# A change to a kernel

A Trainium2 kernel in raw Bass. Each change is traced through the code before it is run; then its result is given, and at the end why.

## The inputs

From the reference program:

~~~python
D_MODEL = 1024
BATCH = 1
SEQ = 256
DEPTH = 1
MIX_WIDTH = 256
CONV_K = 3
GMLP_GROUPS = 4
GMLP_CHUNK = 128
HEAD_DIM = 64
SB_HEADS = MIX_WIDTH // HEAD_DIM
FOX_HEADS = MIX_WIDTH // HEAD_DIM
Q_BLOCK = 128
N_BRANCH = 4
FFN_HIDDEN = -(-8 * D_MODEL // (3 * 256)) * 256
EPS = 1e-6
IN_SPLIT_SIZES = (MIX_WIDTH, MIX_WIDTH, MIX_WIDTH, 2 * MIX_WIDTH, MIX_WIDTH, MIX_WIDTH, MIX_WIDTH,
                  MIX_WIDTH, MIX_WIDTH, MIX_WIDTH, FOX_HEADS, N_BRANCH * D_MODEL)
N_IN = sum(IN_SPLIT_SIZES)
GRID_W = 64
CTX_LEN = 256
N_HEADS = 8
HEAD_DIM_2 = D_MODEL // 16
QK_W = N_HEADS * 2 * HEAD_DIM_2
V_W = N_HEADS * 2 * HEAD_DIM_2
ATTN_SCALE = HEAD_DIM_2 ** -0.5
ROT_FREQS = HEAD_DIM_2 // 4
ROPE_BASE = 10000.0
LAMBDA_STD = 0.1
F_GROUPS = 4
F_GROUP_DIM = D_MODEL // 8
F_W = F_GROUPS * F_GROUP_DIM
Q_OFF = 0
K_OFF = Q_OFF + QK_W
V_OFF = K_OFF + QK_W
F_OFF = V_OFF + V_W
GA_OFF = F_OFF + F_W
GF_OFF = GA_OFF + D_MODEL
PROJ_W = GF_OFF + D_MODEL
N_GROUPS = 4
def setup_inputs(seed=0):
    out = dict(first_inputs(seed))
    for name, value in second_inputs(seed + 1).items():
        if name != "x":
            out[name + "_2"] = value
    return out
def setup_inputs(seed=0):
    import zlib
    import numpy as np
    out = dict(_drawn_inputs(seed))
    spreads = {}
    factors = {'gmlp_ln_g': 5.027,
     'gmlp_ln_b': 8.0,
     'fox_q_norm_g': 7.164,
     'fox_k_norm_g': 6.886,
     'b_mod_2': 3.91,
     'norm1_g_2': 8.0,
     'norm2_g_2': 7.775,
     'lam_q1_2': 64.0,
     'lam_k1_2': 64.0,
     'lam_q2_2': 6.037,
     'lam_k2_2': 5.57,
     'subln_g_2': 8.0,
     'b_router_group_2': 8.0,
     'b_router_expert_2': 8.0,
     'final_g_2': 8.15}
    for name, (base, spread) in spreads.items():
        noise = np.random.default_rng([zlib.crc32(name.encode()), seed]).standard_normal(out[name].shape)
        drawn = base * np.exp(spread * noise) if base else spread * noise
        out[name] = __import__('jax').numpy.asarray(drawn.astype(out[name].dtype))
    for name, factor in factors.items():
        out[name] = (out[name] * factor).astype(out[name].dtype)
    return out
~~~

## The kernel

This version passes the check below. Parts that the changes do not touch are left out, as marked.

~~~python
from contextlib import ExitStack
import numpy as np
import concourse.bass as bass
from concourse import mybir
F32 = mybir.dt.float32
F32R = mybir.dt.float32r
ALU = mybir.AluOpType
ACT = mybir.ActivationFunctionType
AX = mybir.AxisListType
P = 128
D = 1024
SEQ = 256
KT = D // P
TT = SEQ // P
MIX = 256
# ... lines 16 to 19 left out
HD = 64
HEADS2 = 8
# ... lines 22 to 26 left out
EPS = 1e-6
NEG = -1e30
COL = 512
# ... lines 30 to 70 left out
    at, start = {}, 0
    for name, a in parts.items():
        at[name] = (start, a.shape[1])
        start += a.shape[1]
    return np.concatenate(list(parts.values()), 1).astype(np.float32), at
TABLES, TABLE_AT = shape_tables()
# ... lines 77 to 83 stand in the diff
    def cols(w, start, n=COL):
        return w[:, start:start + n].rearrange("(k p) n -> p k n", p=P)
    w_in, w_ffn, w_in2, w_mod = a["w_in"][0], a["w_ffn_in"][0], a["w_in_2"][0], a["w_mod_2"][0]
    out = [("in", cols(w_in, s, min(COL, GATE_RAW - s))) for s in W_IN_STARTS]
    out += [("gate", cols(w_in, GATE_RAW + COL * i)) for i in range(8)]
    wb = a["w_branch"][0].rearrange("n c d -> (n c) d")
    out += [("branch", cols(wb, COL * h)) for h in range(2)]
    out += [("out1", cols(a["w_out"][0], COL * h)) for h in range(2)]
    wo = a["w_ffn_out"][0]
    def ffn(kind, i):
# ... lines 94 to 96 left out
        return kind, cols(w_ffn, COL * i + (FFN if kind == "ffn_u" else 0), n)
    mod = [("mod_T", cols(w_mod, D * part + COL * h)) for part in (0, 1, 3, 4) for h in range(2)]
# ... lines 99 to 105 left out
    for name, start, n in (("q", Q_OFF, 2), ("k", K_OFF, 2), ("v", V_OFF, 2), ("f", F_OFF, 1), ("g2", GA_OFF, 4)):
        out += [(name, cols(w_in2, start + COL * i)) for i in range(n)]
    out.append(("fo", a["w_four_out_2"][0].rearrange("(k p) n -> p k n", p=P)))
    out.append(("mod_g1", cols(w_mod, 2 * D)))
    out += [("ao", cols(a["w_attn_out_2"][0], COL * h)) for h in range(2)]
    out.append(("mod_g1", cols(w_mod, 2 * D + COL)))
    out += [("out2", cols(a["w_out_2"][0], COL * h)) for h in range(2)]
    out += [("mod_g2", cols(w_mod, 5 * D + COL * h)) for h in range(2)]
    gate, up, down = (a[f"w_exp_{n}_2"][0] for n in ("gate", "up", "down"))
    out.append(("eg", cols(gate[0], 0)))
    for e in range(NEXP):
        out.append(("eu", cols(up[e], 0)))
        if e + 1 < NEXP:
            out.append(("eg", cols(gate[e + 1], 0)))
# ... lines 120 to 123 left out
    for c, (name, src) in enumerate(chunks):
# ... lines 125 to 149 left out
def block_pair_kernel(nc, a, out):
    chunks = plan_chunks(a)
    pieces, units, units_of = plan_units(chunks)
    index = {}
# ... lines 154 to 157 left out
    with ctx:
        def sb(name, shape, dt=F32):
            return ctx.enter_context(nc.sbuf_tensor(name, shape, dt))
        sems = {}
        def sem(name):
            if name not in sems:
                sems[name] = ctx.enter_context(nc.semaphore(name))
            return sems[name]
        ring = sb("ring", [P, RING * SLOT])
        tables = sb("tables_sb", [P, RESIDENT])
        x = sb("x_sb", [P, TT, D])
        w_hi = sb("w_hi", [P, UNITS * UNIT], F32R)
        w_lo = sb("w_lo", [P, UNITS * UNIT], F32R)
        acts = sb("acts", [P, 10240], F32R)
        arena = sb("arena", [P, 19456])
# ... lines 173 to 179 stand in the diff
        modT = sb("modT", [P, 4, KT, 2])
        silu_c = sb("silu_c", [P, KT, 2])
        crowded = sb("crowded", [1, 1], mybir.dt.int32)
        half_root = sb("half_root", [P, 16])
        st = sb("st", [P, 416])
        PG = ctx.enter_context(nc.psum_tensor("gemm_ps", [P, 4, 512], F32))
        PM = ctx.enter_context(nc.psum_tensor("mix_ps", [P, 4, 512], F32))
# ... lines 187 to 200 left out
        def feat(name, j=0):
            s, _ = ROWS[name]
            return feat_cols[:, s + j:s + j + 1]
# ... lines 204 to 212 left out
        FQK = at(10248, TT, 512)
# ... lines 214 to 223 left out
        TMP = at(14872, TT, COL)
# ... lines 225 to 230 left out
        V2 = at(6144, 4, D)
        SG2 = at(10240, TT, 2 * D)
        O = at(14336, TT, D)
        FN = at(14336, TT, COL)
        DT = at(15360, 2, 512)
        PP = at(16384, 2, 2, 512)
        RAW = at(16384, 2, 2, SEQ)
        ROT = at(17408, 2, 2, SEQ)
        AA = at(18432, 2, 512)
# ... lines 240 to 244 left out
        Y = at(2048, TT, D)
        XN3 = at(4096, TT, D)
        G2 = at(6144, D)
        JUNK3 = at(0, D)
        TF2 = at(8192, KT, SEQ)
# ... lines 250 to 267 left out
        four = acts[:, 8192:10240].rearrange("p (h k q) -> p h k q", h=2, k=4)
# ... lines 269 to 276 left out
        ds = st[:, 160:208]
# ... lines 278 to 295 left out
        def after(u, n=3):
            v = split_units[min(units[u]["split"] + n, len(split_units) - 1)]
            late = units_of[index["mod_g2"][0]][0]
            return min(v, late) if u < late else v
        def make_hi(act, u):
# ... lines 301 to 304 left out
            nc.scalar.activation(part(w_hi, u), raw_unit(u), ACT.Copy).then_inc(hi_made, 1)
# ... lines 306 to 309 left out
        step = {}
        n_steps = 0
        for name, n in (("in", 6), ("gate", 8), ("branch", 8), ("out1", 2), ("ffn", 20),
                        ("q", 2), ("k", 4), ("v", 4), ("f", 1), ("g2", 4),
# ... lines 314 to 322 left out
        made = [sem("pair0_made"), sem("pair1_made")]
        freed = [sem("pair0_freed"), sem("pair1_freed")]
        def pair_wait(eng, p, bank):
            eng.wait_ge(made[p % 2], 2 * (p // 2) + 1 + bank)
        def pair_free_wait(eng, p):
            if p >= 2:
# ... lines 329 to 334 stand in the diff
        NORM = {"x1": 0, "x2": 1, "ctx": 2, "x3": 3, "x4": 4, "last": 5}
        squares = sem("squares")
        SIDE = {}
        for g in range(GROUPS):
            e = PER_GROUP * g
            if g >= 1:
# ... lines 341 to 354 left out
        def last_product(i):
            def of_step(p):
                return made[p % 2], 2 * (p // 2) + 2
# ... lines 358 to 363 left out
            if name in ("eg", "eu"):
                p = step["exp"] + c
                return made[p % 2], 2 * (p // 2) + (1 if name == "eg" else 2)
            steps = {"branch": step["branch"] + 4 * c + 3, "k": step["k"] + 2 * c + 1, "v": step["v"] + 2 * c + 1,
                     "fo": step["y"] + 1, "ao": step["y"] + 3 + c,
# ... lines 369 to 379 left out
        def whole_chunk(half, k=KT):
# ... lines 381 to 383 left out
        def _(sp):
# ... lines 385 to 394 left out
            for i, q in enumerate(pieces):
# ... lines 396 to 401 left out
                src = chunks[q["chunk"]][1][:, q["k0"]:q["k0"] + q["ks"], :]
                sp.dma_start(raw(i), src).then_inc(landed[i % RING], 16)
# ... lines 404 to 415 left out
            for t in range(TT):
                sp.wait_ge(sem("out_ready"), t + 1)
                sp.dma_start(out[0, t * P:(t + 1) * P, :], XN3[:, t, :]).then_inc(sem("out_sent"), 16)
            sp.wait_ge(sem("out_sent"), 16 * TT)
        @block.gpsimd
        def _(pool):
            def load(dst, src, name, n=16):
                pool.dma_start(dst, src).then_inc(sem(name), n)
# ... lines 424 to 435 left out
            norm_roots("x1")
            load(lnw[:, 0, :], a["gmlp_ln_g"].partition_broadcast(P), "small")
            load(lnw[:, 1, :], a["gmlp_ln_b"].partition_broadcast(P), "small")
            load(qk_g[:, 0, :], a["fox_q_norm_g"].partition_broadcast(P), "small")
            load(qk_g[:, 1, :], a["fox_k_norm_g"].partition_broadcast(P), "small")
            for g in range(4):
# ... lines 442 to 448 stand in the diff
            load(rb[:, 4:20], a["b_router_expert_2"].partition_broadcast(P), "small2")
            at_unit = [0]
            def lo_up_to(u):
                while at_unit[0] <= u:
                    if units[at_unit[0]]["maker"] == "pool":
                        make_lo(pool, at_unit[0])
                    at_unit[0] += 1
            def end_of(name, c=-1):
                return units_of[index[name][c]][-1]
            lo_up_to(end_of("in", 2) + 3)
            root(gm[:, 2:4])
            lo_up_to(end_of("in", 4) + 3)
            root(fs[:, 40:56])
            lo_up_to(end_of("out1"))
            norm_roots("x2")
            pool.wait_ge(squares, 2 * NORM["x2"] + 2)
            load(CTX, a["ctx_2"][0].rearrange("(t p) d -> p t d", p=P), "ctx_in")
            norm_roots("ctx")
# ... lines 467 to 475 stand in the diff
            load(FINAL, a["final_g_2"].rearrange("(o n) -> o n", o=1).partition_broadcast(P), "late_in")
            load(wr[:, :, 0:4], a["w_router_group_2"][0].rearrange("(k p) n -> p k n", p=P), "late_in")
            load(wr[:, :, 4:20], a["w_router_expert_2"][0].rearrange("(k p) n -> p k n", p=P), "late_in")
            load(IOTA, a["tables"][:, RESIDENT:RESIDENT + WINDOWS * P], "late_in")
            lo_up_to(end_of("out2"))
            norm_roots("x4")
            lo_up_to(len(units) - 1)
            norm_roots("last")
        @block.tensor
        def _(pe):
# ... lines 486 to 488 left out
            def turn(name, src):
                j = TURN[name]
                pe.wait_ge(rows_ready, TT * (j + 1))
                for b in range(4):
                    for k in (2 * b, 2 * b + 1):
                        for t in range(TT):
                            last = nc.tensor.transpose(bank_of(j, k)[:, t * P:(t + 1) * P], src[:, t, k * P:(k + 1) * P], ident)
# ... lines 496 to 500 left out
            def product(c, outs, first=True, final=True, after_unit=()):
                for n, u in enumerate(units_of[c]):
                    product_unit(u, outs, first, final)
                    if n < len(after_unit):
                        after_unit[n]()
            def product_unit(u, outs, first, final):
                unit = units[u]
                if second_half and unit["k0"] + unit["ks"] > 4 and chunks[unit["chunk"]][0] != "fo":
                    pe.wait_ge(cols_dve, max(second_half))
                    second_half.clear()
                pe.wait_ge(hi_made, unit["split"] + 1)
                pe.wait_ge(lo_made[unit["maker"]], unit["lo"] + 1)
                hi, lo = part(w_hi, u), part(w_lo, u)
                at_end = u == units_of[unit["chunk"]][-1]
                for dst, kind, x_of, sel, opens, (s, n) in outs:
                    for j in range(unit["ks"]):
                        k = unit["k0"] + j
                        a_, b_ = first and k == 0 and opens, final and at_end and j == unit["ks"] - 1
                        xh, xl, wh, wl = x_of(0, k), x_of(1, k), hi[:, j, sel], lo[:, j, sel]
                        if kind == "rows":
                            mm(dst, xh, wh, start=a_, stop=False, skip_group_check=True)
                            mm(dst, xh, wl, start=False, stop=False, skip_group_check=True)
                            last = mm(dst, xl, wh, start=False, stop=b_, skip_group_check=True)
                        else:
                            mm(dst, wh, xh, start=a_, stop=False, skip_group_check=True)
                            mm(dst, wh, xl, start=False, stop=False, skip_group_check=True)
                            last = mm(dst, wl, xh, start=False, stop=b_, skip_group_check=True)
                    if at_end and n:
                        last.then_inc(s, n)
                if not at_end:
                    last.then_inc(sem("unit_used"), 1)
            def tokens(r, t, k0=0, src=None):
                v = place[:, r] if src is None else src
                return lambda h, k: v[:, h, k0 + k, t * P:(t + 1) * P]
            def rows(p, x_of, n=COL):
# ... lines 536 to 551 left out
            for c in range(2):
                pair_free_wait(pe, step["in"] + c)
# ... lines 554 to 561 left out
            pair_free_wait(pe, p)
            product(i + 2, half_rows(p, 0, halves[0]) + half_cols(p, 1, MIX))
            p = step["in"] + 3
            pair_free_wait(pe, p)
            product(i + 3, half_cols(p, 0, 0) + half_rows(p, 1, halves[1]))
            for c in (4, 5):
                pair_free_wait(pe, step["in"] + c)
# ... lines 569 to 643 left out
            for c in range(8):
                pair_free_wait(pe, step["gate"] + c)
# ... lines 646 to 649 left out
            for half in range(2):
                c = index["branch"][half]
                for u in units_of[c]:
# ... lines 653 to 655 left out
                    pair_free_wait(pe, p)
# ... lines 657 to 659 left out
                    for t in range(TT):
# ... lines 661 to 665 left out
                        last.then_inc(made[p % 2], 1)
            turn("merged", XN)
            cols_ready("merged")
            for half in range(2):
                pair_free_wait(pe, step["out1"] + half)
# ... lines 671 to 676 left out
            def modulation(c):
                p = mod_step(c)
                pair_free_wait(pe, p)
# ... lines 680 to 683 left out
                last.then_inc(made[p % 2], 2)
# ... lines 685 to 689 left out
            def up(chunk, p, r):
                pair_free_wait(pe, p)
# ... lines 692 to 710 left out
            for c in range(2):
                pair_free_wait(pe, step["q"] + c)
# ... lines 713 to 722 left out
            for c in range(2):
                p = step["k"] + 2 * c
                pair_free_wait(pe, p)
                pair_free_wait(pe, p + 1)
                product(index["k"][c], [(bank(p + m // 2, m % 2), "cols", lambda h, k: place[:, :, h, k, :],
                                         slice(m * P, (m + 1) * P), True, (made[(p + m // 2) % 2], 1)) for m in range(4)],
                        after_unit=pieces_between(2 + 2 * c))
            for c in range(2):
                p = step["v"] + 2 * c
                pair_free_wait(pe, p)
                pair_free_wait(pe, p + 1)
                product(index["v"][c], [(bank(p + t // 2, t % 2), "rows", tokens(t // 2, t % 2), slice(0, COL), True,
                                         (made[(p + t // 2) % 2], 1)) for t in range(4)],
                        after_unit=pieces_between(6) if c == 0 else ())
            pair_free_wait(pe, step["f"])
            product(index["f"][0], rows(step["f"], lambda t: tokens(1, t)))
# ... lines 739 to 752 left out
            def scores(n):
                hd, t = n // TT, n % TT
                if n >= 1:
                    pe.wait_ge(sem("probs"), 2 * n)
                for c in range(2):
                    last = mm(PM[:, c, :], QT[c * HD:(c + 1) * HD, hd, t * P:(t + 1) * P], KTT[c * HD:(c + 1) * HD, hd, :], start=True, stop=True)
                last.then_inc(sem("scores"), 1)
            def probs_turn(n):
                pe.wait_ge(sem("diff"), n + 1)
                if n >= 1:
                    pe.wait_ge(sem("diff_T"), n)
                for k in range(4):
                    last = nc.tensor.transpose(PM[:, 2, k * P:(k + 1) * P], PP[:, n % 2, 0, k * P:(k + 1) * P], ident)
                last.then_inc(sem("diff_turned"), 1)
            def heads_out(n):
                hd, t = n // TT, n % TT
# ... lines 769 to 777 stand in the diff
            for n in range(N + 2):
                if n < N:
                    c, q = n // 4, n % 4
                    p = step["g2"] + c
                    if q == 0:
# ... lines 783 to 788 stand in the diff
                    heads_out(n - 2)
            def mod_rows(name, which, c, k0=0, k1=KT):
                p = step["y"] + 2 + 3 * c if name == "mod_g1" else step[name] + c
                if k0 == 0:
                    pair_free_wait(pe, p)
                w = whole(index[name][c])
                for k in range(k0, k1):
                    mm(bank(p, 0), SB[:, k, :], w(k), start=(k == 0), stop=False)
# ... lines 797 to 807 stand in the diff
            cols_ready("heads")
            for half in range(2):
                pair_free_wait(pe, step["y"] + 3 + half)
                product(index["ao"][half], rows(step["y"] + 3 + half, lambda t: tokens(0, t)))
            mod_rows("mod_g1", 0, 1, 0, KT // 2)
            turn("y2", Y)
            mod_rows("mod_g1", 0, 1, KT // 2, KT)
            cols_ready("y2")
            for half in range(2):
                pair_free_wait(pe, step["out2"] + half)
                product(index["out2"][half], rows(step["out2"] + half, lambda t: tokens(1, t)))
            mod_rows("mod_g2", 1, 0)
            turn("x4", XN3)
            cols_ready("x4")
            pe.wait_ge(cols_act, TURN["x4"] + 1)
            for t in range(TT):
                for k in range(KT):
                    last = mm(PM[:, 0, t * 20:(t + 1) * 20], TF2[:, k, t * P:(t + 1) * P], wr[:, k, :], start=(k == 0), stop=(k == KT - 1))
# ... lines 826 to 871 left out
            pair_free_wait(pe, step["exp"])
# ... lines 873 to 879 left out
            for e in range(NEXP):
# ... lines 881 to 883 left out
                if e + 1 < NEXP:
                    if (e + 1) % PER_GROUP == 0:
                        pe.wait_ge(sem("xs_ready"), 2 * ((e + 1) // PER_GROUP + 1))
                    pair_free_wait(pe, p + 1)
# ... lines 888 to 913 left out
            with pe.If(again == 1):
                for p in (step["exp"] + NEXP - 2, step["exp"] + NEXP - 1):
                    pe.wait_ge(freed[p % 2], 2 * (p // 2 + 1))
# ... lines 917 to 947 left out
        def _(act):
            A = nc.scalar.activation
            chain = [0]
            def link(ins):
                chain[0] += 1
                ins.then_inc(sem("act_chain"), 1)
                act.wait_ge(sem("act_chain"), chain[0])
            at_unit = [0]
            def hi_up_to(u):
                while at_unit[0] <= min(u, len(units) - 1):
                    if units[at_unit[0]]["maker"]:
                        make_hi(act, at_unit[0])
                    at_unit[0] += 1
            def hi_for(name, c=-1):
                hi_up_to(after(units_of[index[name][c]][-1]))
            def take(p, b, out, fn=ACT.Copy, src=None, **kw):
                pair_wait(act, p, b)
                A(out, bank(p, b) if src is None else src, fn, **kw).then_inc(freed[p % 2], 1)
            def norm_squares(name, src, junk):
                j = NORM[name]
                for t in range(TT):
                    A(junk, src[:, t, :], ACT.Square, accum_out=ss[:, 2 * j + t:2 * j + t + 1]).then_inc(squares, 1)
                    act.wait_ge(squares, 2 * j + t + 1)
            def cols(name, r, full, scale=None, shift=None):
                j = TURN[name]
                for k in range(4, KT):
                    if k % 2 == 0:
                        act.wait_ge(turned, 4 * j + k // 2 + 1)
                    src = PM[:, k // 2, (k % 2) * SEQ:(k % 2 + 1) * SEQ]
                    kw = {}
                    fn = ACT.Copy
                    if scale is not None:
                        kw["scale"] = scale(k)
                    if shift is not None:
                        kw["bias"] = shift(k)
                        fn = ACT.Identity
                    link(A(full[:, k, :], src, fn, **kw))
                if r is None:
                    act.nop().then_inc(cols_act, 1)
                else:
                    A(place[:, r, 0, 4:KT, :], full[:, 4:KT, :], ACT.Copy).then_inc(cols_act, 1)
# ... lines 989 to 1001 left out
            A(U, bank(p + 1, 1), ACT.Gelu_apprx_tanh).then_inc(freed[(p + 1) % 2], 1)
# ... lines 1003 to 1006 left out
            act.nop().then_inc(freed[(p + 2) % 2], 1)
            pair_wait(act, p + 2, 1)
            A(SQ, bank(p + 2, 1), ACT.Copy).then_inc(sem("stick_qk"), 1)
            act.wait_ge(sem("stick_qk"), 1)
            act.nop().then_inc(freed[(p + 2) % 2], 1)
            hi_for("in", 3)
            pair_wait(act, p + 3, 0)
            A(SK, bank(p + 3, 0), ACT.Copy).then_inc(sem("stick_qk"), 1)
            act.wait_ge(sem("stick_qk"), 2)
            act.nop().then_inc(freed[(p + 3) % 2], 1)
            pair_wait(act, p + 3, 1)
            A(SV, bank(p + 3, 1), ACT.Copy).then_inc(sem("stick_v"), 1)
            act.wait_ge(sem("stick_v"), 1)
            act.nop().then_inc(freed[(p + 3) % 2], 1)
# ... lines 1021 to 1024 left out
            for t in range(TT):
                pair_wait(act, p + 5, t)
                link(A(FV[:, t, :], bank(p + 5, t)[:, 0:MIX], ACT.Copy))
                A(FR[:, t, :], bank(p + 5, t)[:, MIX:MIX + 4], ACT.Copy).then_inc(freed[(p + 5) % 2], 1)
# ... lines 1029 to 1033 left out
            def fox_T():
                act.wait_ge(sem("fox_turned"), 1)
                link(A(FT[:, 0:2, :], PM[:, 0, :], ACT.Copy))
                A(FT[:, 2:4, :], PM[:, 1, :], ACT.Copy).then_inc(sem("fox_T"), 1)
# ... lines 1038 to 1062 left out
            A(silu_c[:, :, 1], feats("c_ctx_2", 0, 8), ACT.Silu).then_inc(sem("silu_c"), 1)
# ... lines 1064 to 1069 left out
            for c in range(6):
# ... lines 1071 to 1077 left out
                for b in range(2 if c < FFN_GROUPS - 1 else 1):
# ... lines 1079 to 1081 left out
                    act.nop().then_inc(freed[p % 2], 1 if c < FFN_GROUPS - 1 else 2)
            hi_for("ffn_o")
            act.wait_ge(sem("lam_sums"), 2)
            A(ds[:, 2:4], ds[:, 0:2], ACT.Exp).then_inc(sem("lam_exp"), 1)
# ... lines 1086 to 1091 left out
            for j in range(4):
# ... lines 1093 to 1097 left out
                A(RAW[:, j % 2, :, :], bank(p, j % 2), ACT.Copy).then_inc(sem("rope_raw"), 1)
                act.wait_ge(sem("rope_raw"), j + 1)
                act.nop().then_inc(freed[p % 2], 1)
            for j in range(4):
# ... lines 1102 to 1104 left out
                for b in range(2):
                    pair_wait(act, p, b)
                    link(A(KTT[:, 2 * j + b, 0:SEQ], bank(p, b)[:, 0:SEQ], ACT.Copy))
                    ins = A(RAW[:, j % 2, b, :], bank(p, b)[:, SEQ:512], ACT.Copy)
# ... lines 1109 to 1113 left out
                    act.nop().then_inc(freed[p % 2], 1)
            for j in range(4):
                p = step["v"] + j
                hi_for("v", j // 2)
                for b in range(2):
                    pair_wait(act, p, b)
                    c = j // 2
                    A(V2[:, 2 * (j % 2) + b, c * COL:(c + 1) * COL], bank(p, b), ACT.Copy).then_inc(sem("v_copied"), 1)
                    act.wait_ge(sem("v_copied"), 2 * j + b + 1)
                    act.nop().then_inc(freed[p % 2], 1)
# ... lines 1124 to 1126 left out
            for t in range(TT):
                pair_wait(act, p, t)
                A(FN[:, t, :], bank(p, t), ACT.Copy).then_inc(sem("four_rows"), 1)
                act.wait_ge(sem("four_rows"), t + 1)
                act.nop().then_inc(freed[p % 2], 1)
            for g in range(4):
                act.wait_ge(sem("four_1"), g + 1)
                if g >= 2:
# ... lines 1135 to 1142 stand in the diff
                for c in range(2):
                    A(PP[:, n % 2, c, :], PM[:, c, :], ACT.Exp, scale=HD ** -0.5, bias=ds[:, 16 + 2 * (n % 2) + c:17 + 2 * (n % 2) + c],
                      accum_out=ds[:, 20 + 2 * (n % 2) + c:21 + 2 * (n % 2) + c]).then_inc(sem("probs"), 1)
# ... lines 1146 to 1161 stand in the diff
                A(G1[:, c * COL:(c + 1) * COL], bank(p, 0), ACT.Copy).then_inc(sem("g1_rows"), 1)
# ... lines 1163 to 1171 stand in the diff
                p = step["mod_g2"] + c
                pair_wait(act, p, 1)
                A(G2[:, c * COL:(c + 1) * COL], bank(p, 0), ACT.Copy).then_inc(sem("g2_rows"), 1)
                act.wait_ge(sem("g2_rows"), c + 1)
                act.nop().then_inc(freed[p % 2], 2)
            act.wait_ge(sem("x_3"), 4)
            norm_squares("x4", x, JUNK4)
            second_gate(0)
            cols("x4", None, TF2, scale=lambda k: modT[:, 3, k, 0:1], shift=lambda k: modT[:, 2, k, 0:1])
            hi_up_to(units_of[index["eg"][0]][-1])
            def side(job):
# ... lines 1183 to 1192 left out
                for i in range(4):
                    k = 4 * half + i
                    ins = A(XF[:, k, :], PM[:, 3, i * P:(i + 1) * P], ACT.Identity, scale=modT[:, 3, k, 0:1], bias=modT[:, 2, k, 0:1])
# ... lines 1196 to 1199 left out
                A(win_T[:, g % 2, 0, 4 * half:4 * half + 4, :], XF[:, 4 * half:4 * half + 4, :], ACT.Copy).then_inc(sem("xs_hi"), 1)
# ... lines 1201 to 1211 left out
            for e in range(NEXP):
# ... lines 1213 to 1218 left out
                act.nop().then_inc(freed[p % 2], 1)
# ... lines 1220 to 1226 left out
                A(hs[:, e % 2, 0, :, :], PM[:, 2, :].rearrange("p (k q) -> p k q", k=4), ACT.Copy).then_inc(sem("hidden_hi"), 1)
# ... lines 1228 to 1241 left out
        def _(dve):
            V_ = nc.vector
            chain = [0]
            def link(ins):
                chain[0] += 1
                ins.then_inc(sem("vec_chain"), 1)
                dve.wait_ge(sem("vec_chain"), chain[0])
            roots = [0]
            def inv_sqrt(ins):
                roots[0] += 1
                ins.then_inc(sem("var_ready"), 1)
                dve.wait_ge(sem("root_ready"), roots[0])
            def norm_rows(name, src, dst, g_turn):
                j = NORM[name]
                for t in range(TT):
# ... lines 1257 to 1260 left out
                    if g_turn:
                        ins.then_inc(rows_ready, 1)
# ... lines 1263 to 1265 left out
            def lo_up_to(u):
                while at_unit[0] <= min(u, len(units) - 1):
                    if units[at_unit[0]]["maker"] == "dve":
                        make_lo(dve, at_unit[0])
                    at_unit[0] += 1
            def lo_for(name, c=-1):
                lo_up_to(after(units_of[index[name][c]][-1]))
            def split(dst_hi, dst_lo, src, last_sem):
                link(V_.tensor_copy(dst_hi, src))
                V_.tensor_tensor(dst_lo, src, dst_hi, ALU.subtract).then_inc(sem(last_sem), 1)
            def cols(name, r, full, scale=None, shift=None):
                j = TURN[name]
                for k in range(4):
                    if k % 2 == 0:
                        dve.wait_ge(turned, 4 * j + k // 2 + 1)
                    src = PM[:, k // 2, (k % 2) * SEQ:(k % 2 + 1) * SEQ]
                    if scale is None:
                        ins = V_.tensor_copy(full[:, k, :], src)
                    elif shift is None:
                        ins = V_.tensor_scalar(full[:, k, :], src, scale(k), None, ALU.mult)
                    else:
                        ins = V_.tensor_scalar(full[:, k, :], src, scale(k), shift(k), ALU.mult, ALU.add)
                if r is None:
                    ins.then_inc(cols_dve, 2)
                    return
                link(ins)
                link(V_.tensor_copy(place[:, r, 0, 0:4, :], full[:, 0:4, :]))
                V_.tensor_tensor(place[:, r, 1, 0:4, :], full[:, 0:4, :], place[:, r, 0, 0:4, :], ALU.subtract).then_inc(cols_dve, 1)
                dve.wait_ge(cols_act, j + 1)
                V_.tensor_tensor(place[:, r, 1, 4:KT, :], full[:, 4:KT, :], place[:, r, 0, 4:KT, :], ALU.subtract).then_inc(cols_dve, 1)
            def modulation(c):
# ... lines 1297 to 1301 left out
                V_.tensor_tensor(dst, bank(p, 0)[:, 0:8].rearrange("p (m c) -> p m c", c=2),
                                 feats("b_mod_2", b0, 4).unsqueeze(2).to_broadcast([P, 4, 2]), ALU.add).then_inc(freed[p % 2], 2)
                dve.wait_ge(freed[p % 2], 2 * (p // 2 + 1))
                if c in (3, 7):
                    g = "norm1_g_2" if c == 3 else "norm2_g_2"
                    V_.scalar_tensor_tensor(modT[:, part, :, :], modT[:, part, :, :], 1.0,
                                            feats(g, 0, 8).unsqueeze(2).to_broadcast([P, KT, 2]), ALU.add, ALU.mult).then_inc(sem("mod_cols"), 1)
# ... lines 1309 to 1323 left out
            dve.wait_ge(freed[p % 2], 2)
            V_.tensor_tensor(XC[:, :, 2:SEQ + 2], CC, bank(p + 1, 0).rearrange("p (j q) -> p j q", j=2), ALU.mult).then_inc(freed[(p + 1) % 2], 1)
            dve.wait_ge(freed[(p + 1) % 2], 2)
            for j in range(2):
                y = CC[:, j, :]
                link(V_.tensor_scalar(y, XC[:, j, 0:SEQ], feat("w_conv", j), None, ALU.mult))
                link(V_.scalar_tensor_tensor(y, XC[:, j, 1:SEQ + 1], feat("w_conv", 2 + j), y, ALU.mult, ALU.add))
                link(V_.scalar_tensor_tensor(y, XC[:, j, 2:SEQ + 2], feat("w_conv", 4 + j), y, ALU.mult, ALU.add))
# ... lines 1332 to 1340 left out
            sq = TMP[:, :, 0:MIX]
# ... lines 1342 to 1346 left out
            V_.tensor_tensor(V, V, lnw[:, 1, :].unsqueeze(1).to_broadcast([P, TT, MIX]), ALU.add).then_inc(sem("spatial_v"), 1)
            dve.wait_ge(freed[(p + 4) % 2], 2 * ((p + 4) // 2 + 1))
            nh = 2 * HEADS1
            heads = FQK.rearrange("p t (h d) -> p t h d", d=HD)
# ... lines 1351 to 1357 left out
            for n in range(2):
                hv = heads[:, :, n * HEADS1:(n + 1) * HEADS1, :]
                for t in range(TT):
                    ins = V_.tensor_tensor(hv[:, t], hv[:, t], qk_g[:, n, :].unsqueeze(1).to_broadcast([P, HEADS1, HD]), ALU.mult)
# ... lines 1362 to 1365 left out
            dve.wait_ge(freed[(p + 5) % 2], 2 * ((p + 5) // 2 + 1))
            V_.tensor_tensor(FR, FR, bf[:, :].unsqueeze(1).to_broadcast([P, TT, HEADS1]), ALU.add).then_inc(sem("fox_abs"), 1)
# ... lines 1368 to 1376 left out
            V_.tensor_tensor(T3, T3, tab("strict").unsqueeze(1).to_broadcast([P, 4, 384]), ALU.mult).then_inc(sem("stick_l"), 1)
# ... lines 1378 to 1380 left out
            V_.tensor_copy(NLF.rearrange("p t h n -> p (t h) n"), fs[:, 0:8].unsqueeze(2).to_broadcast([P, 8, P])).then_inc(sem("fox_f"), 1)
# ... lines 1382 to 1384 left out
            dve.wait_ge(freed[(p + 1) % 2], 2)
# ... lines 1386 to 1388 left out
            for j in range(2):
                ins = V_.tensor_tensor(y4[:, j], m4[:, j], bs[:, j, :].unsqueeze(1).to_broadcast([P, TT, P]), ALU.add)
# ... lines 1391 to 1414 left out
            V_.tensor_tensor(T2[:, :, P:384], T2[:, :, P:384], fs[:, 36:40].unsqueeze(2).to_broadcast([P, 4, 2 * P]), ALU.mult).then_inc(sem("fox_p"), 1)
# ... lines 1416 to 1419 left out
            for half in range(2):
                for n in range(4):
                    p = step["branch"] + 4 * half + n
                    for t in range(TT):
                        pair_wait(dve, p, t)
                        if (half, n, t) == (0, 0, 0):
                            dve.wait_ge(freed[(step["gate"] + 7) % 2], 2 * ((step["gate"] + 7) // 2 + 1))
                            dve.wait_ge(freed[(step["gate"] + 6) % 2], 2 * ((step["gate"] + 6) // 2 + 1))
                        g = sg(2 * n + half, t)
                        m = XN[:, t, half * COL:(half + 1) * COL]
                        if n == 0:
                            V_.tensor_tensor(m, g, bank(p, t), ALU.mult).then_inc(freed[p % 2], 1)
                        else:
                            tmp = TMP[:, t, :]
                            V_.tensor_tensor(tmp, g, bank(p, t), ALU.mult).then_inc(freed[p % 2], 1)
                            dve.wait_ge(freed[p % 2], 2 * (p // 2) + t + 1)
                            ins = V_.tensor_tensor(m, m, tmp, ALU.add)
                            if half == 1 and n == 3:
                                ins.then_inc(rows_ready, 1)
                            else:
                                link(ins)
            cols("merged", 0, TF)
            for half in range(2):
                p = step["out1"] + half
                for t in range(TT):
# ... lines 1445 to 1448 left out
                    V_.nop().then_inc(freed[p % 2], 1)
# ... lines 1450 to 1453 left out
            cols("x2", 1, TF, scale=lambda k: feat("norm_ffn_g", k))
            def first_gather():
                lo_up_to(units_of[index["eg"][0]][-1])
# ... lines 1457 to 1460 left out
            def hidden(p, buf, dst, tiles, done):
                for b in range(tiles // 2):
                    pair_wait(dve, p, b)
                    V_.tensor_tensor(buf[:, 2 * b:2 * b + 2, :], buf[:, 2 * b:2 * b + 2, :],
                                     bank(p, b).rearrange("p (j q) -> p j q", j=2), ALU.mult).then_inc(freed[p % 2], 1 if tiles == 4 else 2)
                dve.wait_ge(freed[p % 2], 2 * (p // 2 + 1))
                split(dst[:, 0, 0:tiles, :], dst[:, 1, 0:tiles, :], buf[:, 0:tiles, :], done)
            for c in range(FFN_GROUPS):
# ... lines 1469 to 1471 left out
                    dve.wait_ge(sem("ffn_made"), c - 1)
                if c >= 1:
                    modulation(c + 1)
                hidden(up_step(c), SILU[:, c % 2], hidden_at(0)[:, c % 2],
                       4 if c < FFN_GROUPS - 1 else 2, "ffn_hidden")
                if c == 3:
# ... lines 1478 to 1484 stand in the diff
            dve.wait_ge(sem("lam_exp"), 1)
# ... lines 1486 to 1492 stand in the diff
                    xs = x[:, t, half * COL:(half + 1) * COL]
                    V_.tensor_tensor(xs, xs, PM[:, 2 * t + half, :], ALU.add).then_inc(sem("x_2"), 1)
            modulation(7)
            dve.wait_ge(sem("x_2"), 4)
            norm_rows("x3", x, X3_ROWS, True)
            dve.wait_ge(sem("mod_cols"), 2)
            cols("ctx", 0, TF, scale=lambda k: modT[:, 1, k, 1:2], shift=lambda k: modT[:, 0, k, 1:2])
            cols("x3", 1, TF, scale=lambda k: modT[:, 1, k, 0:1], shift=lambda k: modT[:, 0, k, 0:1])
            for j in range(8):
# ... lines 1502 to 1505 left out
                link(V_.tensor_tensor(rot, PM[:, j % 2, :].rearrange("p (a q) -> p a q", a=2),
                                      tab("sin").unsqueeze(1).to_broadcast([P, 2, SEQ]), ALU.mult))
                link(V_.tensor_tensor(dst, raw, tab("cos").unsqueeze(1).to_broadcast([P, 2, SEQ]), ALU.mult))
# ... lines 1509 to 1511 left out
            for g in range(4):
                dve.wait_ge(sem("four_2"), g + 1)
                split(four[:, 0, g, :], four[:, 1, g, :], PM[:, 2 + g % 2, 0:SEQ], "four_B")
            N = HEADS2 * TT
            for n in range(N):
                nm = ds[:, 16 + 2 * (n % 2):18 + 2 * (n % 2)]
                sums = ds[:, 20 + 2 * (n % 2):22 + 2 * (n % 2)]
                dve.wait_ge(sem("scores"), n + 1)
                link(V_.tensor_reduce(ds[:, 8:10], PM[:, 0:2, :], AX.X, ALU.max))
                V_.tensor_scalar(nm, ds[:, 8:10], -HD ** -0.5, None, ALU.mult).then_inc(sem("nmax"), 1)
                if n >= 1:
                    dve.wait_ge(sem("diff_turned"), n)
                    if n >= 3:
                        dve.wait_ge(sem("heads_made"), n - 2)
# ... lines 1526 to 1556 stand in the diff
                    pair_wait(dve, p, t)
# ... lines 1558 to 1571 stand in the diff
                for t in range(TT):
                    pair_wait(dve, p, t)
                    xs = x[:, t, half * COL:(half + 1) * COL]
                    tmp = XN3[:, t, half * COL:(half + 1) * COL]
                    V_.tensor_tensor(tmp, G1[:, half * COL:(half + 1) * COL], bank(p, t), ALU.mult).then_inc(freed[p % 2], 1)
                    dve.wait_ge(freed[p % 2], 2 * (p // 2) + t + 1)
                    V_.tensor_tensor(xs, xs, tmp, ALU.add).then_inc(sem("x_3"), 1)
                    dve.wait_ge(sem("x_3"), 2 * half + t + 1)
            norm_rows("x4", x, XN3, True)
            cols("x4", None, TF2, scale=lambda k: modT[:, 3, k, 0:1], shift=lambda k: modT[:, 2, k, 0:1])
            dve.wait_ge(sem("logits"), 1)
            L = ms[:, 0:40].rearrange("p (t n) -> p t n", t=TT)
            V_.tensor_tensor(L, PM[:, 0, 0:40].rearrange("p (t n) -> p t n", t=TT), rb[:, :].unsqueeze(1).to_broadcast([P, TT, 20]),
# ... lines 1585 to 1587 left out
            rev = tab("rev").unsqueeze(1).to_broadcast([P, TT, 4])
            def small(s, n):
                return ms[:, s:s + TT * n].rearrange("p (t n) -> p t n", t=TT) if n > 1 else ms[:, s:s + TT]
            def spread(v, n=4):
                return v.unsqueeze(2).to_broadcast([P, TT, n])
            def first_max(src, top, hot, tmp):
                link(V_.tensor_reduce(top, src, AX.X, ALU.max))
                link(V_.tensor_tensor(hot, src, spread(top), ALU.is_equal))
                link(V_.tensor_tensor(hot, hot, rev, ALU.mult))
                link(V_.tensor_reduce(tmp, hot, AX.X, ALU.max))
                link(V_.tensor_tensor(hot, hot, spread(tmp), ALU.is_equal))
# ... lines 1599 to 1605 left out
            link(V_.tensor_reduce(first, rank, AX.X, ALU.add))
# ... lines 1607 to 1678 left out
            def add_expert(acc_rows, e, window, waits, done):
                gate = SLOT_GATES[:, window, e:e + 1]
                for half in range(2):
# ... lines 1682 to 1685 left out
                    else:
                        ins = V_.scalar_tensor_tensor(acc, PM[:, half, :], gate, acc, ALU.mult, ALU.add)
# ... lines 1688 to 1693 left out
            for e in range(NEXP):
# ... lines 1695 to 1702 left out
                V_.nop().then_inc(freed[p % 2], 1)
# ... lines 1704 to 1761 left out
            for t in range(TT):
                V_.tensor_tensor(XN3[:, t, :], XN3[:, t, :], FINAL, ALU.mult).then_inc(sem("out_ready"), 1)
# ... lines 1764 to 1781 left out
~~~

## The check

Each version is built for the chip and then run in the instruction-level simulator with its race detector on. The run must end, and the outputs must be finite and agree with the reference within bounds. A version can fail by a data race, a semaphore race, a deadlock, NaN or inf, wrong values, a read of memory that it has not written, or a refusal by the build. The simulator fills memory that was never written with NaN and refuses most reads of bytes that still belong to an earlier tile.

## Change 1, to the kernel above

~~~diff
--- before.py
+++ after.py
@@ -77,7 +77,7 @@
 RESIDENT = TABLE_AT["slots"][0]
 ROWS = {}
 for _name, _n in (("norm_mix_g", 8), ("norm_ffn_g", 8), ("norm1_g_2", 8), ("norm2_g_2", 8), ("c_2", 8),
-                  ("c_ctx_2", 8), ("b_mod_2", 48), ("w_conv", 6)):
+                  ("c_ctx_2", 8), ("b_mod_2", 48), ("w_conv", 6), ("subln_g_2", 1)):
     ROWS[_name] = (sum(n for _, n in ROWS.values()), _n)
 N_ROWS = sum(n for _, n in ROWS.values())
 def plan_chunks(a):
@@ -173,7 +173,7 @@
         feat_cols = sb("feat_cols", [P, N_ROWS])
         lnw = sb("lnw", [P, 2, MIX])
         qk_g = sb("qk_g", [P, 2, HD])
-        subln = sb("subln", [P, P])
+        junk_head = sb("junk_head", [P, P])
         bs = sb("bs", [P, 2, P])
         bf = sb("bf", [P, HEADS1])
         rb = sb("rb", [P, 20])
@@ -329,6 +329,8 @@
                 eng.wait_ge(freed[p % 2], 2 * (p // 2))
         def bank(p, b):
             return PG[:, 2 * (p % 2) + b, :]
+        def head_slot(n):
+            return PM[:, 3, n % 2 * P:(n % 2 + 1) * P]
         TURN = {"x1": 0, "merged": 1, "x2": 2, "ctx": 3, "x3": 4, "heads": 5, "y2": 6, "x4": 7}
         rows_ready, turned = sem("rows_ready"), sem("turned")
         cols_dve, cols_act = sem("cols_by_vector"), sem("cols_by_scalar")
@@ -442,7 +444,6 @@
                 h = 64 * (g % 2)
                 load(bs[h:h + 64, g // 2, :], a["b_spatial"][0, g:g + 1, :].partition_broadcast(64), "small")
             load(bf[:, :], a["fox_forget_b"].partition_broadcast(P), "small")
-            load(subln[:, :], a["subln_g_2"].partition_broadcast(P), "small2")
             for j, n in enumerate(("lam_q1_2", "lam_k1_2", "lam_q2_2", "lam_k2_2")):
                 load(lamv[:, j, :], a[n].partition_broadcast(P), "small2")
             load(rb[:, 0:4], a["b_router_group_2"].partition_broadcast(P), "small2")
@@ -467,9 +468,8 @@
             lo_up_to(units_of[index["q"][0]][-1])
             norm_roots("x3")
             lo_up_to(end_of("g2"))
-            lo_up_to(units_of[index["fo"][0]][1])
+            lo_up_to(end_of("fo"))
             root(ds[:, 32:48])
-            lo_up_to(units_of[index["fo"][0]][-1])
             pool.wait_ge(sem("heads_rows"), HEADS2 * TT)
             load(BM[0:1, 0, :], a["b_mod_2"][:, 2 * D:3 * D], "late_in")
             load(BM[0:1, 1, :], a["b_mod_2"][:, 5 * D:6 * D], "late_in")
@@ -769,9 +769,15 @@
                 pe.wait_ge(sem("diff_T"), n + 1)
                 if n >= 1:
                     pe.wait_ge(sem("heads_rows"), n)
+                    pe.wait_ge(sem("heads_squares"), n)
                 for k in range(4):
-                    last = mm(PM[:, 3, 0:P], AA[:, n % 2, k * P:(k + 1) * P], V2[:, k, hd * P:(hd + 1) * P], start=(k == 0), stop=(k == 3))
+                    last = mm(head_slot(n), AA[:, n % 2, k * P:(k + 1) * P], V2[:, k, hd * P:(hd + 1) * P], start=(k == 0), stop=(k == 3))
                 last.then_inc(sem("heads_made"), 1)
+            y0 = step["y"]
+            fo_outs = [(bank(y0 + half, t), "rows", tokens(None, t, src=four), slice(half * COL, (half + 1) * COL), True,
+                        (made[(y0 + half) % 2], 1)) for half in range(2) for t in range(TT)]
+            def fo_unit(i):
+                product_unit(units_of[index["fo"][0]][i], fo_outs, True, True)
             pe.wait_ge(sem("four_B"), 4)
             pe.wait_ge(sem("kv_ready"), 8)
             N = HEADS2 * TT
@@ -783,6 +789,13 @@
                         pair_free_wait(pe, p)
                     product_unit(units_of[index["g2"][c]][q], rows(p, lambda t: tokens(1, t)), True, True)
                     scores(n)
+                elif n == N:
+                    pair_free_wait(pe, y0)
+                    pair_free_wait(pe, y0 + 1)
+                    fo_unit(0)
+                    fo_unit(1)
+                else:
+                    fo_unit(2)
                 if 1 <= n <= N:
                     probs_turn(n - 1)
                 if n >= 2:
@@ -797,11 +810,7 @@
                 if k1 == KT:
                     pe.wait_ge(sem("late_in"), 96)
                     mm(bank(p, 0), ones[0:1, :], BM[0:1, which, c * COL:(c + 1) * COL], start=False, stop=True).then_inc(made[p % 2], 2)
-            p = step["y"]
-            pair_free_wait(pe, p)
-            pair_free_wait(pe, p + 1)
-            product(index["fo"][0], [(bank(p + half, t), "rows", tokens(None, t, src=four), slice(half * COL, (half + 1) * COL), True,
-                                      (made[(p + half) % 2], 1)) for half in range(2) for t in range(TT)])
+            fo_unit(3)
             pe.wait_ge(sem("sb_ready"), 1)
             mod_rows("mod_g1", 0, 0)
             turn("heads", O)
@@ -1135,8 +1144,18 @@
                     act.wait_ge(sem("four_2"), g - 1)
                 A(DT[:, g % 2, :], PM[:, g % 2, :], ACT.Copy).then_inc(sem("four_A"), 1)
             N = HEADS2 * TT
+            def head_rows(m):
+                hd, t = m // TT, m % TT
+                act.wait_ge(sem("heads_made"), m + 1)
+                A(O[:, t, hd * P:(hd + 1) * P], head_slot(m), ACT.Copy).then_inc(sem("heads_rows"), 1)
+                if m >= 1:
+                    act.wait_ge(sem("heads_squares"), m)
+                A(junk_head[:, :], head_slot(m), ACT.Square,
+                  accum_out=ds[:, 32 + t * HEADS2 + hd:33 + t * HEADS2 + hd]).then_inc(sem("heads_squares"), 1)
             for n in range(N):
                 hi_up_to(after(units_of[index["g2"][n // 4]][n % 4]))
+                if n >= 3:
+                    head_rows(n - 3)
                 act.wait_ge(sem("nmax"), n + 1)
                 if n >= 2:
                     act.wait_ge(sem("diff_turned"), n - 1)
@@ -1146,16 +1165,12 @@
                 if n % 4 == 3:
                     c = n // 4
                     for t in range(TT):
-                        take(step["g2"] + c, t, SG2[:, t, c * COL:(c + 1) * COL], ACT.Sigmoid)
-                if n >= 1:
-                    act.wait_ge(sem("heads_made"), n)
-                    m = n - 1
-                    A(O[:, m % TT, (m // TT) * P:(m // TT + 1) * P], PM[:, 3, 0:P], ACT.Copy).then_inc(sem("heads_rows"), 1)
-            act.wait_ge(sem("heads_made"), N)
-            m = N - 1
-            A(O[:, m % TT, (m // TT) * P:(m // TT + 1) * P], PM[:, 3, 0:P], ACT.Copy).then_inc(sem("heads_rows"), 1)
+                        take(step["g2"] + c, t, SG2[:, t, c * COL:(c + 1) * COL], ACT.Tanh, scale=0.5)
+            head_rows(N - 3)
+            hi_up_to(units_of[index["fo"][0]][-1])
+            head_rows(N - 2)
+            head_rows(N - 1)
             hi_for("fo")
-            act.wait_ge(sem("heads_rows"), N)
             def first_gate(c):
                 p = step["y"] + 2 + 3 * c
                 pair_wait(act, p, 1)
@@ -1163,9 +1178,9 @@
                 act.wait_ge(sem("g1_rows"), c + 1)
                 act.nop().then_inc(freed[p % 2], 2)
             first_gate(0)
-            cols("heads", 0, TF2)
+            cols("heads", 0, TF2, scale=lambda k: feat("subln_g_2"))
             hi_for("ao", 1)
-            cols("y2", 1, TF2)
+            cols("y2", 1, TF2, scale=lambda k: 0.5)
             first_gate(1)
             hi_for("out2", 1)
             def second_gate(c):
@@ -1478,7 +1493,7 @@
                     dve.wait_ge(sem("ctx_in"), 16)
                     norm_rows("ctx", CTX, XN2, True)
             lo_for("ffn_o")
-            dve.wait_ge(sem("small2"), 16 * 7)
+            dve.wait_ge(sem("small2"), 16 * 6)
             for j in range(2):
                 link(V_.tensor_tensor(lamv[:, 2 * j, :], lamv[:, 2 * j, :], lamv[:, 2 * j + 1, :], ALU.mult))
                 V_.tensor_reduce(ds[:, j:j + 1], lamv[:, 2 * j, :], AX.X, ALU.add).then_inc(sem("lam_sums"), 1)
@@ -1486,7 +1501,7 @@
             link(V_.tensor_tensor(ds[:, 4:5], ds[:, 2:3], ds[:, 3:4], ALU.subtract))
             lam = ds[:, 5:6]
             link(V_.tensor_scalar(lam, ds[:, 4:5], 0.2, None, ALU.add))
-            link(V_.tensor_scalar(subln[:, :], subln[:, :], 0.8, None, ALU.mult))
+            link(V_.tensor_scalar(feat("subln_g_2"), feat("subln_g_2"), 0.8, None, ALU.mult))
             dve.wait_ge(sem("ffn_made"), FFN_GROUPS)
             for t in range(TT):
                 for half in range(2):
@@ -1526,31 +1541,27 @@
                     V_.tensor_copy(AA[:, (n - 1) % 2, :], PM[:, 2, :]).then_inc(sem("diff_T"), 1)
                 dve.wait_ge(sem("probs"), 2 * n + 2)
                 link(V_.reciprocal(ds[:, 12:14], sums))
-                link(V_.tensor_tensor(ds[:, 14:15], ds[:, 13:14], lam, ALU.mult))
-                link(V_.tensor_scalar(PP[:, n % 2, 1, :], PP[:, n % 2, 1, :], ds[:, 14:15], None, ALU.mult))
+                link(V_.tensor_scalar(PP[:, n % 2, 1, :], PP[:, n % 2, 1, :], ds[:, 13:14], lam, ALU.mult, ALU.mult))
                 V_.scalar_tensor_tensor(PP[:, n % 2, 0, :], PP[:, n % 2, 0, :], ds[:, 12:13], PP[:, n % 2, 1, :],
                                         ALU.mult, ALU.subtract).then_inc(sem("diff"), 1)
             dve.wait_ge(sem("diff_turned"), N)
             V_.tensor_copy(AA[:, (N - 1) % 2, :], PM[:, 2, :]).then_inc(sem("diff_T"), 1)
             V_.tensor_copy(SB, silu_c[:, :, 0:1].to_broadcast([P, KT, P])).then_inc(sem("sb_ready"), 1)
+            dve.wait_ge(sem("heads_squares"), N)
+            r = ds[:, 32:48]
+            inv_sqrt(V_.tensor_scalar(r, r, 1.0 / P, EPS, ALU.mult, ALU.add))
             dve.wait_ge(sem("heads_rows"), N)
-            hv = O.rearrange("p t (h d) -> p (t h) d", d=P)
-            sq = XN3.rearrange("p t (h d) -> p (t h) d", d=P)
-            r = ds[:, 32:48]
-            link(V_.tensor_tensor(sq, hv, hv, ALU.mult))
-            link(V_.tensor_reduce(r, sq, AX.X, ALU.add))
-            inv_sqrt(V_.tensor_scalar(r, r, 1.0 / P, EPS, ALU.mult, ALU.add))
-            link(V_.tensor_tensor(hv, hv, r.unsqueeze(2).to_broadcast([P, 16, P]), ALU.mult))
             for t in range(TT):
                 ht = O[:, t, :].rearrange("p (h d) -> p h d", d=P)
-                V_.tensor_tensor(ht, ht, subln[:, :].unsqueeze(1).to_broadcast([P, HEADS2, P]), ALU.mult).then_inc(rows_ready, 1)
+                rt = r[:, t * HEADS2:(t + 1) * HEADS2]
+                V_.tensor_tensor(ht, ht, rt.unsqueeze(2).to_broadcast([P, HEADS2, P]), ALU.mult).then_inc(rows_ready, 1)
             for half in range(2):
                 p = step["y"] + half
                 for t in range(TT):
                     pair_wait(dve, p, t)
                     g = SG2[:, t, D + half * COL:D + (half + 1) * COL]
-                    V_.tensor_tensor(Y[:, t, half * COL:(half + 1) * COL], g, bank(p, t), ALU.mult).then_inc(freed[p % 2], 1)
-            cols("heads", 0, TF2)
+                    V_.scalar_tensor_tensor(Y[:, t, half * COL:(half + 1) * COL], g, 1.0, bank(p, t), ALU.add, ALU.mult).then_inc(freed[p % 2], 1)
+            cols("heads", 0, TF2, scale=lambda k: feat("subln_g_2"))
             for half in range(2):
                 p = step["y"] + 3 + half
                 for t in range(TT):
@@ -1558,14 +1569,14 @@
                     g = SG2[:, t, half * COL:(half + 1) * COL]
                     tmp = XN3[:, t, 0:COL]
                     ys = Y[:, t, half * COL:(half + 1) * COL]
-                    V_.tensor_tensor(tmp, g, bank(p, t), ALU.mult).then_inc(freed[p % 2], 1)
+                    V_.scalar_tensor_tensor(tmp, g, 1.0, bank(p, t), ALU.add, ALU.mult).then_inc(freed[p % 2], 1)
                     dve.wait_ge(freed[p % 2], 2 * (p // 2) + t + 1)
                     ins = V_.tensor_tensor(ys, ys, tmp, ALU.add)
                     if half == 1:
                         ins.then_inc(rows_ready, 1)
                     else:
                         link(ins)
-            cols("y2", 1, TF2)
+            cols("y2", 1, TF2, scale=lambda k: 0.5)
             dve.wait_ge(sem("g1_rows"), 2)
             for half in range(2):
                 p = step["out2"] + half
~~~

### Trace

1. Hunks in order.
- `ROWS` gains `("subln_g_2", 1)`, and `feat_cols` grows by one column.
- `subln` becomes `junk_head` [P, P].
- `head_slot(n)` is PM bank 3, columns 0:128 or 128:256.
- Pool: the `subln` load goes (`small2` loses one DMA). All `fo` lo units now precede `root(ds[:, 32:48])`.
- PE: `heads_out` also waits on `heads_squares` and writes `head_slot(n)`. `fo` is split into units 0 and 1 at n=16, unit 2 at n=17, unit 3 after the loop.
- ACT: `head_rows(m)` copies and squares with `accum_out` into `ds[:, 32:48]`, three trips late. Sigmoid becomes Tanh with scale 0.5. The final `heads_rows` wait goes. `cols` gets scales.
- DVE: `small2` wait 16*6; 0.8 applied to the feature column; `lam` fused into a `tensor_scalar`; sums taken from ACT; gates become (g+1)*bank; scales added.

2. `small2`: four `lamv` loads and two `rb` loads give 6 × 16 = 96, which matches `16 * 6`. The old count of 7 included `subln`.

3. Who writes `feat("subln_g_2")`? N_ROWS goes from 6×8+48+6 = 102 to 103. The vector has 128 elements (`subln` was [P, P]), so one row fits. The loader of `feat_cols` is left out; the diff touches only `ROWS`. DVE scales the column under `link`. ACT reads it in `cols("heads")` after `turned`, which follows `rows_ready` from later DVE instructions. Ordered, provided the loader walks `ROWS`.

4. Arithmetic. sigmoid(z) = 0.5·(tanh(z/2)+1). Both terms of `Y` carry (g+1), and the 0.5 is applied in `cols("y2")` on both engines. After the turn, partition p of tile k is feature 128k+p, that is head k, element p, so one column serves every k. The sum lands at `32 + t*8 + hd`, and `rt = r[:, t*8:(t+1)*8]` reads it in that order. `ds[:, 13:14]` and `lam` are both fp32 pointer scalars, as the skill requires of a pair. Each new `scalar_tensor_tensor` has one PSUM tensor input. The values are the same function.

5. Bank 3, PE against ACT. N = 16. `heads_out(n)` waits `heads_rows ≥ n` and `heads_squares ≥ n`, so both reads of head n−1 are complete before any write. `head_rows(m)` waits `heads_made ≥ m+1`, and `heads_out(m+1)` cannot start until `head_rows(m)` is done. Both readers sit on ACT. `start=(k == 0)` clears bits only, and the other slot has already been read. No conflict on this bank.

6. Does the three-trip lag deadlock? PE trip i issues the g2 unit, `scores(i)`, `probs_turn(i−1)`, `heads_out(i−2)`. `heads_out(i−2)` needs `head_rows(i−3)`, which ACT issues at the top of its trip i, after `hi_up_to` and before the `nmax` wait.
- i=2: `heads_out(0)` has no ACT wait.
- i=3: `heads_out(1)` needs `head_rows(0)`, which needs `heads_made ≥ 1` from PE trip 2.
- i=8: `heads_out(6)` needs `head_rows(5)` in ACT trip 8. ACT trip 7 needs `nmax ≥ 8`, `diff_turned ≥ 6` and `take` of g2 chunk 1, all from PE trip 7 or earlier.
- `hi_up_to(after(unit i))` now has to finish before PE trip i ends. The waits in `make_hi` are left out. Formerly `heads_out(i−2)` needed the copy at the end of ACT trip i−2, so this dependence is tighter by two trips. With a lookahead of 3 split units and PE already past unit i, it closes if `UNITS` is at least 3; `UNITS` is not printed.

7. Tail. PE trip 16 waits for `freed` of steps y0−2 and y0−1. If `y` follows `g2` (line left out), these come from `take` in ACT trips 11 and 15, which need PE trip 15 only. `fo_unit(0)` and `fo_unit(1)` need hi for g2-last+1 and +2; ACT trip 15 makes hi up to +3, covering units 0 to 2. `heads_out(14)` needs `head_rows(13)`, the first call after the ACT loop. Then `hi_up_to(fo[-1])` makes unit 3, needing at most a slot freed by units PE has issued by trip 16 or 17. `heads_out(15)` needs `head_rows(14)`, which comes after that hi, and `fo_unit(2)` precedes `heads_out(15)`. Pool makes all `fo` lo units before `root`, so `fo_unit(2)` does not hang behind the root. The `four_B ≥ 4` wait precedes the loop. No cycle among the printed lines.

8. Unit count and flags. The g2 loop indexes `units_of[...][q]` with q 0 to 3, so a 8×512 chunk has four units. `fo` is [P, 4, 1024], the same 4096 elements, so four units. `start` is set at k == 0 in unit 0, and `made` rises at `at_end` in unit 3. The four accumulators are PG banks, and the interleaved matmuls write PM banks 2 and 3 only.

9. ACT neighbours. Copy and Square both read the slot and write different buffers. `junk_head` write-after-write is closed by `act.wait_ge(sem("heads_squares"), m)`. The `accum_out` columns are distinct; `ds[:, 32:48]` overlaps none of 0:24. DVE reads `r` after `heads_squares ≥ 16` and `O` after `heads_rows ≥ 16`.

10. `O` aliases `FN` (14336) and `DT` (15360 to 16384). The first write to `O` is now at ACT trip 3, later than before and behind `heads_made ≥ 1`, hence behind PE's `four_B ≥ 4`. `O` ends at 16384, where `PP` begins.

11. Removed waits. `act.wait_ge(sem("heads_rows"), N)` goes: next ACT writes `G1`, `TF2` and `place`. `TF2` (8192 to 10240) overlaps `V2`, last read by `heads_out(15)`, which ACT saw through `heads_made ≥ 16`. The position of `G1` is left out; `first_gate` waits on `mod_rows`, which follows `late_in`, which Pool issues after `heads_rows ≥ 16`. That chain replaces the wait.

12. Removed DVE links. The reciprocal keeps its `link` before the fused `tensor_scalar` reads `ds[:, 13:14]`. `SB` is written before the `heads_squares` wait as before. `inv_sqrt` waits `root_ready` before `rt` is read. The two in-place `ht` multiplies touch different t. The `AA` overwrite for head n−1 still waits `heads_made ≥ n−2`, covering reader n−3.

13. `Y` (2048 to 4096) is now written earlier relative to PE? The DVE writes still follow `heads_rows ≥ 16` and `pair_wait`; `SG2` reads follow `take` through `heads_squares ≥ 16`? That semaphore marks a later ACT instruction, as `heads_rows` did, and ACT's queue is strict FIFO by the Trainium skill, PSUM page. In `cols("y2")` the constant 0.5 is an immediate on both engines, which the skill allows. A pointer scale with `ACT.Copy` is an operand form the ScalarE page lists.

14. Weighing. No fault follows from the printed lines. The open points are the unseen `feat_cols` loader, with its possible DMA count, and the `make_hi` slot waits. The riskiest new access is the PE write to bank 3 beside the Square read, closed by `pe.wait_ge(sem("heads_squares"), n)`. The forecast is a pass.

Verdict before the run: it passes the check (chance of passing: 77 in 100).

### Result

The version passed the check. It also gave the right result on a Trainium2 chip.

## Why change 1 passed

A near version failed with a data race:

~~~text
PsumBankConflict: PSUM bank conflict (core 0): PE WRITE(mix_ps) and the earlier Activation READ(mix_ps) both use PSUM bank 7, partitions 0-31, and nothing orders them: the earlier instruction is Activation instruction #314 and engine PE is only synchronized with Activation instructions through #311.
Prior Instruction I-9325 : ACT Activation out=[dt.float32@junk_head_set:[[128, 128], [1, 128]], dt.float32@st_set+192:[[416, 128], [1, 1]]] in=[dt.float32@mix_ps_set+1536:[[2048, 128], [1, 128]], 0, 1, 0] func=ActivationFunctionType.Square  update:S[heads_squares]++1
[cut]
~~~

From that version to this one:

~~~diff
--- before.py
+++ after.py
@@ -331,5 +331,5 @@
             return PG[:, 2 * (p % 2) + b, :]
         def head_slot(n):
-            return PM[:, 3, n % 4 * P:(n % 4 + 1) * P]
+            return PM[:, 3, n % 2 * P:(n % 2 + 1) * P]
         TURN = {"x1": 0, "merged": 1, "x2": 2, "ctx": 3, "x3": 4, "heads": 5, "y2": 6, "x4": 7}
         rows_ready, turned = sem("rows_ready"), sem("turned")
@@ -768,7 +768,7 @@
                 hd, t = n // TT, n % TT
                 pe.wait_ge(sem("diff_T"), n + 1)
-                if n >= 4:
-                    pe.wait_ge(sem("heads_rows"), n - 3)
-                    pe.wait_ge(sem("heads_squares"), n - 3)
+                if n >= 1:
+                    pe.wait_ge(sem("heads_rows"), n)
+                    pe.wait_ge(sem("heads_squares"), n)
                 for k in range(4):
                     last = mm(head_slot(n), AA[:, n % 2, k * P:(k + 1) * P], V2[:, k, hd * P:(hd + 1) * P], start=(k == 0), stop=(k == 3))
@@ -1167,7 +1167,9 @@
                     for t in range(TT):
                         take(step["g2"] + c, t, SG2[:, t, c * COL:(c + 1) * COL], ACT.Tanh, scale=0.5)
+            head_rows(N - 3)
+            hi_up_to(units_of[index["fo"][0]][-1])
+            head_rows(N - 2)
+            head_rows(N - 1)
             hi_for("fo")
-            for m in range(N - 3, N):
-                head_rows(m)
             def first_gate(c):
                 p = step["y"] + 2 + 3 * c
~~~

The riskiest place is PM bank 3. `heads_out(n)` writes `head_slot(n)` there, and `head_rows(m)` now reads that bank twice on ACT, by Copy and by Square. The Trainium skill, "PSUM — Partial Sum Buffer", states the rule: two engines in one bank and quadrant collide even at disjoint columns, so the guard goes by bank, not by address. The waits `pe.wait_ge(sem("heads_rows"), n)` and `pe.wait_ge(sem("heads_squares"), n)` hold the matmuls of head n until both reads of head n−1 are complete. In the other direction `act.wait_ge(sem("heads_made"), m + 1)` holds the reads until the matmuls end.

The near version used four slots, `n % 4 * P`, and waited only for `n - 3`, from n = 4 on. That orders the write of head n after the reads of head n−4, the previous user of the same columns, and no further. For n up to 13 the `probs` wait in `scores(n + 2)` already covers the reads up to head n−2, which ACT issues before those Exp instructions, but nothing orders the write against the reads of head n−1. The message names the Square into `junk_head` with its accumulator at `st_set+192`, which is `ds[:, 32:33]` (160 + 32), so head 0; its input `mix_ps_set+1536` is 3 × 512, slot 0. The PE write is cut from the message, but the printed loop leaves only `heads_out(1)`, in other columns of the same bank with no wait that reaches `head_rows(0)`: `heads_out(0)` precedes the read, and `heads_out(2)` follows `scores(4)`, whose wait for `probs` ≥ 8 covers ACT trip 3. The order of the ACT tail does not touch head 0.

The trace in hindsight. The forecast was right. Step 5 decided it: both ACT reads of head n−1 complete before any write of head n to bank 3, though it did not state the by-bank rule. Steps 3, 6, 7, 8 and 11 rested on left-out lines: the `feat_cols` loader, the waits in `make_hi` and the value of `UNITS`, the order of `y` after `g2`, the unit size in `plan_units`, the position of `G1`. The threshold of 3 in step 6 was a guess. The pass settles them for this run: the new column was loaded, `fo` ran in four units, and no cycle formed.

To carry over. When matmul outputs rotate through column slots of one PSUM bank, check that each PE write waits for every earlier read of that bank by another engine, a newly added second read included, and not only for the last user of the same slot.
